# A change to a kernel

A Trainium2 kernel in Tile for eight cores. Each change is traced through the code before it is run; then its result is given, and at the end why.

## The inputs

From the reference program:

~~~python
D_MODEL = 1024
BATCH = 1
SEQ = 512
DEPTH = 2
N_A_LAYERS = DEPTH // 2
N_B_LAYERS = DEPTH - N_A_LAYERS
SSM_EXPAND = 2
D_INNER = SSM_EXPAND * D_MODEL
SSM_HEAD_DIM = 64
SSM_HEADS = D_INNER // SSM_HEAD_DIM
SSM_GROUPS = 4
SSM_HEADS_PER_GROUP = SSM_HEADS // SSM_GROUPS
SSM_STATE = 128
SSM_CONV = 4
SSM_CHUNK = 128
SSM_CONV_DIM = D_INNER + 2 * SSM_GROUPS * SSM_STATE
SSM_IN_DIM = D_INNER + SSM_CONV_DIM + SSM_HEADS
ATT_HEAD_DIM = 64
ATT_HEADS = D_MODEL // (2 * ATT_HEAD_DIM)
ATT_V_DIM = 2 * ATT_HEAD_DIM
ATT_BLOCK = 128
K_DIM = ATT_HEADS * 2 * ATT_HEAD_DIM
V_TOTAL = ATT_HEADS * ATT_V_DIM
NUM_BUCKETS = 32
MAX_DISTANCE = 128
FFN_DIM = 256 * ((8 * D_MODEL // 3 + 255) // 256)
FFN_CONV = 3
EPS = 1e-6
kernel_name = 'yoco_mamba2_diffattn_convffn'
~~~

The reference program's inputs, by name, type and shape, before any split over the cores:

~~~text
x: bfloat16 [1, 512, 1024]
ssm_ln_g: bfloat16 [1, 1024]
ssm_in_w: bfloat16 [1, 1024, 5152]
ssm_conv_w: bfloat16 [1, 4, 3072]
ssm_conv_b: bfloat16 [1, 3072]
ssm_dt_bias: bfloat16 [1, 32]
ssm_a_log: bfloat16 [1, 32]
ssm_d: bfloat16 [1, 32]
ssm_norm_g: bfloat16 [1, 2048]
ssm_out_w: bfloat16 [1, 2048, 1024]
kv_ln_g: bfloat16 [1024]
kv_w: bfloat16 [1024, 2048]
k_norm_g: bfloat16 [64]
rel_bias: bfloat16 [32, 8]
attn_ln_g: bfloat16 [1, 1024]
q_w: bfloat16 [1, 1024, 1024]
q_norm_g: bfloat16 [1, 64]
lam_vecs: bfloat16 [1, 4, 64]
subln_g: bfloat16 [1, 128]
attn_out_w: bfloat16 [1, 1024, 1024]
ffn_ln_g: bfloat16 [2, 1024]
ffn_up_w: bfloat16 [2, 1024, 5632]
ffn_conv_w: bfloat16 [2, 3, 5632]
ffn_conv_b: bfloat16 [2, 5632]
ffn_down_w: bfloat16 [2, 2816, 1024]
~~~

## The kernel

This version passes the check below.

~~~python
import math
import numpy as np
import concourse.bass as bass
import concourse.tile as tile
from concourse import mybir
BF = mybir.dt.bfloat16
H = mybir.dt.float16
F32 = mybir.dt.float32
I32 = mybir.dt.int32
A = mybir.ActivationFunctionType
M = mybir.AluOpType
X = mybir.AxisListType.X
C8 = ("core_a", "core_b", "hbm")
GROUPS = [list(range(8))]
EPS = 1e-6
LAM_INIT = 0.8 - 0.6 * math.exp(-0.3)
MAGIC = float(0x5F3759DF)
NEG = -30000.0
NCH = 2
TC = 512 // NCH
TS = TC // 8
NB = TC // 128
FT = [(0, 128), (128, 128), (256, 96)]
def input_shard_spec():
    return {
        "ssm_out_w": (None, C8, None),
        "ssm_norm_g": (None, C8),
        "ssm_dt_bias": (None, C8),
        "ssm_a_log": (None, C8),
        "ssm_d": (None, C8),
        "rel_bias": (None, C8),
        "q_w": (None, None, C8),
        "attn_out_w": (None, C8, None),
        "ffn_down_w": (None, C8, None),
    }
def _bucket(dist):
    n = np.maximum(dist, 0)
    nf = np.maximum(n, 1).astype(np.float32)
    large = 16 + (np.log(nf / np.float32(16)) / np.float32(math.log(8.0)) * np.float32(16)).astype(np.int32)
    return np.where(n < 16, n, np.minimum(large, 31))
def _constants():
    i = np.arange(128)
    ident = np.eye(128, dtype=np.float16)
    triu = (i[:, None] <= i[None, :]).astype(np.float16)
    maskgt = (i[:, None] > i[None, :]).astype(np.float16)
    ones = np.ones((128, 128), np.float16)
    blk = (i[:, None] // 64 == i[None, :] // 64).astype(np.float16)
    c16 = np.concatenate([ident, triu, maskgt, ones, blk], axis=1)
    m = np.arange(384)
    dist = 255 - m
    oh = np.zeros((32, 384), np.float16)
    oh[_bucket(dist), m] += 1
    oh[31, :] -= 1
    oh[:, dist < 0] = 0
    rowmask = np.where(dist < 0, NEG, 0.0).astype(np.float16)
    pad = np.zeros((128, 768), np.float16)
    pad[:32, :384] = oh
    pad[:, 384:] = rowmask[None]
    return np.concatenate([c16, pad], axis=1)
def kernel(tc: tile.TileContext, ins: dict, outs: list) -> None:
    nc = tc.nc
    V, S, P, T = nc.vector, nc.scalar, nc.gpsimd, nc.tensor
    E = mybir.EngineType
    out = outs[0]
    pid = nc.sync.partition_id()
    cdram = nc.inline_tensor(_constants(), name="kconst")
    with tc.sbuf_pool(name="wt", bufs=1) as wp, tc.sbuf_pool(name="wk", bufs=2) as kp, tc.psum_pool(
        name="ps", bufs=1
    ) as pp, tc.tile_pool(name="dr", bufs=1, space=bass.MemoryType.DRAM) as dp, tc.manual_schedule(
        engines={E.PE, E.DVE, E.Activation, E.SP}
    ):
        def mm(name):
            return pp.tile([128, 512], F32, name=name, tag="mm", bufs=4)
        def sx(name, shape=(128, 512), dtype=F32):
            return pp.tile(list(shape), dtype, name=name, tag="sx", bufs=4)
        def bc(ap, shape):
            return ap.to_broadcast(shape)
        def wload(dst, src):
            nc.sync.dma_start(out=dst, in_=src.rearrange("(k p) c -> p k c", p=128))
        xt = wp.tile([NCH * TS, 1024], BF, name="xt")
        nc.sync.dma_start(
            out=xt[:], in_=ins["x"][0].rearrange("(c r t) d -> r c t d", c=NCH, r=8)[bass.ds(pid, 1)].rearrange(
                "o c t d -> (o c) t d"
            )
        )
        kc = wp.tile([128, 1408], H, name="kc")
        nc.scalar.dma_start(out=kc[:, 0:640], in_=cdram[:, 0:640])
        ident, triu, maskgt, ones, blk = (kc[:, j * 128:(j + 1) * 128] for j in range(5))
        onehot, rowmask = kc[0:32, 640:1024], kc[:, 1024:1408]
        g0t = wp.tile([8, 128], BF, name="g0t")
        nc.scalar.dma_start(out=g0t[:], in_=ins["ssm_ln_g"][0].rearrange("(k p) -> k p", p=128))
        win = wp.tile([128, 8, 772], BF, name="win")
        gpo = (pid // 2) * 128
        ssm_in = ins["ssm_in_w"][0]
        pr = wp.tile([128, 704], BF, name="pr")
        V.memset(pr[:], 0.0)
        epst = wp.tile([128, 1], F32, name="epst")
        V.memset(epst[:], EPS)
        cw, cb = ins["ssm_conv_w"][0], ins["ssm_conv_b"]
        bv = wp.tile([128, 12], BF, name="bv")
        for j, nm in enumerate(("ssm_dt_bias", "ssm_a_log", "ssm_d")):
            P.dma_start(out=bv[:, 4 * j:4 * j + 4], in_=ins[nm][0:1, :].to_broadcast([128, 4]))
        gt = wp.tile([37, 128], BF, name="gt")
        def grow(r0, n, src):
            P.dma_start(out=gt[r0:r0 + n, :], in_=src)
        grow(0, 16, ins["ffn_ln_g"].rearrange("l (k p) -> (l k) p", p=128))
        grow(32, 2, ins["ssm_norm_g"][0].rearrange("(k p) -> k p", p=128))
        grow(16, 8, ins["kv_ln_g"][:].rearrange("(k p) -> k p", p=128))
        grow(24, 8, ins["attn_ln_g"][0].rearrange("(k p) -> k p", p=128))
        grow(34, 1, ins["subln_g"][:, :])
        for h in range(2):
            P.dma_start(out=gt[35:36, 64 * h:64 * h + 64], in_=ins["q_norm_g"][0:1, :])
            P.dma_start(out=gt[36:37, 64 * h:64 * h + 64], in_=ins["k_norm_g"][:].unsqueeze(0))
        wload(win[:, :, 768:772], ssm_in[:, bass.ds(pid * 4 + 5120, 4)])
        wload(win[:, :, 512:640], ssm_in[:, bass.ds(gpo + 4096, 128)])
        for q, n, src in ((0, 4, cw), (4, 1, cb)):
            nc.sync.dma_start(
                out=pr[q:q + n, 352:608].rearrange("k (h c) -> k h c", h=2),
                in_=src[:, 2048:3072].rearrange("k (h c) -> k h c", h=2)[:, :, bass.ds(gpo, 128)],
            )
            nc.sync.dma_start(out=pr[q:q + n, 0:256], in_=src[:, bass.ds(pid * 256, 256)])
        wload(win[:, :, 640:768], ssm_in[:, bass.ds(gpo + 4608, 128)])
        wload(win[:, :, 256:512], ssm_in[:, bass.ds(pid * 256 + 2048, 256)])
        gate_n = [0]
        def gate(ap):
            gate_n[0] += 1
            t = wp.tile([1, 16], H, name=f"gate{gate_n[0]}")
            nc.sync.dma_start(out=t[:], in_=ap)
        wup, wdn = [None, None], [None, None]
        def load_ffn(l):
            u = wp.tile([128, 8, 704], BF, name=f"wup{l}")
            for h in range(2):
                wload(u[:, :, 352 * h:352 * h + 352], ins["ffn_up_w"][l][:, bass.ds(pid * 352 + 2816 * h, 352)])
            d = wp.tile([128, 3, 1024], BF, name=f"wdn{l}")
            dw = ins["ffn_down_w"][l]
            nc.sync.dma_start(out=d[:, 0:2, :], in_=dw[0:256, :].rearrange("(k p) c -> p k c", p=128))
            nc.sync.dma_start(out=d[0:96, 2, :], in_=dw[256:352, :])
            wup[l] = u
            wdn[l] = d
        wout = wp.tile([128, 2, 1024], BF, name="wout")
        wqkvh = wp.tile([128, 8, 384], H, name="wqkvh")
        wouth = wp.tile([128, 2, 1024], H, name="wouth")
        wo = wp.tile([128, 1024], BF, name="wo")
        lv = wp.tile([128, 4, 64], BF, name="lv")
        rb = wp.tile([32, 1], BF, name="rb")
        idb = wp.tile([128, 128], BF, name="idb")
        V.tensor_copy(idb[:], ident)
        S.preload_act_table_set("natural_log_exp_and_others")
        spare = []
        def fill(n=1):
            for _ in range(min(n, len(spare))):
                spare.pop(0)()
        pend = []
        def flush():
            while pend:
                pend.pop(0)()
        def table(name):
            S.preload_act_table_set(name)
        LNEXP, SILU = "natural_log_exp_and_others", "silu_and_others"
        def rsqrt(v, shape, name):
            y = kp.tile(shape, F32, name=name + "y")
            a = kp.tile(shape, F32, name=name + "a")
            V.tensor_scalar(y[:].bitcast(I32), v.bitcast(I32), -0.5, MAGIC, M.mult, M.add)
            for _ in range(2):
                V.tensor_tensor(a[:], y[:], y[:], M.mult)
                V.scalar_tensor_tensor(a[:], a[:], -0.5, v, M.mult, M.mult)
                V.scalar_tensor_tensor(y[:], a[:], 1.5, y[:], M.add, M.mult)
                flush()
            return y
        def rsqrt_act(v, shape, name, dtype=F32, **kw):
            y = kp.tile(shape, F32, name=name + "l", bufs=1)
            S.activation(y[:], v, A.Ln, **kw)
            z = kp.tile(shape, dtype, name=name + "e", bufs=1)
            S.activation(z[:], y[:], A.Exp, scale=-0.5)
            return z
        g0p = sx("g0p", (128, 8), BF)
        T.transpose(g0p[:], g0t[:], idb[0:8, 0:8])
        g0 = wp.tile([128, 8], F32, name="g0")
        V.tensor_copy(g0[:], g0p[:])
        xp = sx("xp", (128, 8, NCH * TS), BF)
        for k in range(8):
            T.transpose(xp[:, k, :], xt[:, k * 128:(k + 1) * 128], idb[0:NCH * TS, 0:NCH * TS])
        xres = [wp.tile([128, 8, TS], F32, name=f"xres{c}") for c in range(NCH)]
        xalls = [None] * NCH
        xgs = [None] * NCH
        sqs = [None] * NCH
        def norm1(c, gain):
            xr = xres[c]
            sq = kp.tile([128, 8, TS], BF, name="sq")
            S.activation(sq[:], xr[:], A.Square)
            xg = xr
            if gain is not None:
                xg = kp.tile([128, 8, TS], F32, name="xg")
                P.tensor_tensor(xg[:], xr[:], bc(gain.unsqueeze(2), [128, 8, TS]), M.mult)
            sqs[c], xgs[c] = sq, xg
        def norm2(c, act=False):
            sq, xg = sqs[c], xgs[c]
            ss = sx("ss")
            for k in range(8):
                T.matmul(ss[:, :TS], ones, sq[:, k, :], start=k == 0, stop=k == 7)
            if act:
                r = rsqrt_act(ss[:, :TS], [128, TS], "nr", bias=epst[:], scale=1.0 / 1024)
            else:
                v = kp.tile([128, TS], F32, name="nv")
                V.tensor_scalar(v[:], ss[:, :TS], 1.0 / 1024, EPS, M.mult, M.add)
                r = rsqrt(v[:], [128, TS], "nr")
            xh = kp.tile([128, 8, TS], H, name="xh")
            V.tensor_tensor(xh[:], xg[:], bc(r[:].unsqueeze(1), [128, 8, TS]), M.mult)
            xall = kp.tile([128, 8, 8, TS], H, name="xall")
            with tc.collective(replica_groups=GROUPS, shared_outs=[xall[:]], sems=1, stream=c) as cc:
                inc = cc.remote_dma_broadcast_einops(
                    xall[:].rearrange("p r k t -> p r (k t)"),
                    xh[:].rearrange("p k t -> p (k t)"),
                    remote_sem=cc.sems[0],
                    repeat="R p f -> S p R f",
                )
                cc.wait_inc(cc.sems[0], inc, acquire=[xall[:]])
            xalls[c] = xall
        recs = [None] * NCH
        def exchange(c, snd, width, dtype):
            rec = kp.tile([128, 8, width], dtype, name="rec", tag="rec")
            with tc.collective(replica_groups=GROUPS, shared_outs=[rec[:]], sems=1, stream=c) as cc:
                inc = cc.remote_dma_broadcast_einops(
                    rec[:], snd[:], remote_sem=cc.sems[0], rearrange="R p S f -> S p R f"
                )
                cc.wait_inc(cc.sems[0], inc, acquire=[rec[:]])
            recs[c] = rec
        def project(snd, lhs, rhs):
            n = len(rhs)
            def part(ps, dd, ks):
                for j in range(2):
                    for k in ks:
                        T.matmul(ps[:, j * TC:(j + 1) * TC], lhs(k, 2 * dd + j), rhs[k], start=k == 0, stop=k == n - 1)
            def put(eng, ps, dd, j0, j1):
                o = snd[:, :, (2 * dd + j0) * TS:(2 * dd + j1) * TS].rearrange("p s (j t) -> p j s t", t=TS)
                i = ps[:, j0 * TC:j1 * TC].rearrange("p (j s t) -> p j s t", s=8, t=TS)
                if eng is S:
                    S.copy(o, i)
                else:
                    V.tensor_copy(o, i)
            for dd in range(3):
                ps = mm("pj")
                part(ps, dd, range(n))
                put(S, ps, dd, 0, 2)
            for j, eng in ((0, V), (1, S)):
                ps = mm("pj")
                for k in range(n):
                    T.matmul(ps[:, j * TC:(j + 1) * TC], lhs(k, 6 + j), rhs[k], start=k == 0, stop=k == n - 1)
                put(eng, ps, 3, j, j + 1)
        def reduce_add(c, rec):
            sm = sx("sm")
            for r in range(8):
                T.matmul(sm[:, :TC], ident, rec[:, r, 0:TC], start=r == 0, stop=r == 7)
            xr = xres[c][:].rearrange("p k t -> p (k t)")
            V.tensor_tensor(xr, xr, sm[:, :TC], M.add)
        def warm(n):
            ps = sx("warm")
            for _ in range(n):
                T.matmul(ps[:], ident, kc[:, 0:512], start=True, stop=True)
        for c in range(NCH):
            V.tensor_copy(xres[c][:], xp[:, :, c * TS:(c + 1) * TS])
            norm1(c, g0[:])
            norm2(c, act=True)
            warm(4 if c == 0 else 2)
        par = wp.tile([128, 6, 48], F32, name="par")
        pcols = [(0, 128), (128, 128), (256, 96), (352, 128), (480, 128), (608, 96)]
        pssm = [0, 1, 3, 4]
        def params(b, r0, r1):
            o, n = pcols[b]
            tp = sx("tp", (128, 48), BF)
            T.transpose(tp[0:n, 0:r1], pr[0:r1, o:o + n], idb[0:r1, 0:r1])
            V.tensor_copy(par[0:n, b, r0:r1], tp[0:n, r0:r1])
        dsm = wp.tile([128, 18, 128], H, name="dsm")
        bvf = wp.tile([128, 12], F32, name="bvf")
        aneg = wp.tile([128, 4], F32, name="aneg")
        dch = wp.tile([128, 2], F32, name="dch")
        def sdiag(i):
            for k in range(4):
                V.tensor_scalar(dsm[:, 4 * i + k, :], ident, par[:, pssm[i], k:k + 1], None, M.mult)
        def dskip():
            for i in range(2):
                V.tensor_scalar(dsm[:, 16 + i, :], ident, dch[:, i:i + 1], None, M.mult)
        for i in (2, 3, 0, 1):
            params(pssm[i], 0, 5)
        sdiag(2)
        V.tensor_copy(bvf[:], bv[:])
        S.activation(aneg[:], bvf[:, 4:8], A.Exp)
        for j in range(2):
            dv = bvf[64 * j:64 * j + 64, 8:12].rearrange("p (t j) -> p t j", j=2)[:, :, j]
            V.tensor_copy(dch[64 * j:64 * j + 64, :], dv)
        idf = wp.tile([4, 4], F32, name="idf")
        V.tensor_copy(idf[:], ident[0:4, 0:4])
        g = wp.tile([128, 37], F32, name="g")
        dff = wp.tile([128, 36, 128], H, name="dff")
        def gains():
            gp = sx("gp", (128, 38), BF)
            T.transpose(gp[:, 0:37], gt[:], idb[0:37, 0:37])
            V.tensor_copy(g[:], gp[:, 0:37])
        def fold_out():
            for k in range(2):
                V.tensor_scalar(wouth[:, k, :], wout[:, k, :], g[:, 32 + k:33 + k], None, M.mult)
        def fdiag(l, b, k):
            o, n = pcols[b]
            return lambda: V.tensor_scalar(
                dff[0:n, 18 * l + 3 * b + k, 0:n],
                ident[0:n, 0:n],
                par[0:n, b, 32 + 3 * l + k:33 + 3 * l + k],
                None,
                M.mult,
            )
        gate(xalls[0][0:1, 7, 7, 0:16])
        wload(win[:, :, 0:256], ssm_in[:, bass.ds(pid * 256, 256)])
        nc.sync.dma_start(out=wout[:], in_=ins["ssm_out_w"][0].rearrange("(k p) c -> p k c", p=128))
        load_ffn(0)
        for q, n, src in (
            (32, 6, ins["ffn_conv_w"].rearrange("l k c -> (l k) c")),
            (38, 2, ins["ffn_conv_b"]),
        ):
            nc.sync.dma_start(
                out=pr[q:q + n, :].rearrange("k (h c) -> k h c", h=2),
                in_=src.rearrange("k (h c) -> k h c", h=2)[:, :, bass.ds(pid * 352, 352)],
            )
        sue = wp.tile([128, 4, 3 + 512], H, name="sue")
        V.memset(sue[:, :, 0:3], 0.0)
        sxb = wp.tile([128, 4, 512], H, name="sxb")
        dt = wp.tile([128, 4, 4], F32, name="dt")
        a16 = wp.tile([128, 4, 4], H, name="a16")
        st32 = wp.tile([128, 4, 64], F32, name="st32")
        st16 = wp.tile([128, 4, 64], H, name="st16")
        dec = wp.tile([128, 4, 4, 128], H, name="dec")
        ebc = wp.tile([128, 4, 4, 128], H, name="ebc")
        wde = wp.tile([128, 4, 4], F32, name="wde")
        dtw = [None] * NCH
        def steps(c):
            dq = sx("dq")
            for k in range(8):
                T.matmul(dq[0:4, :TC], win[:, k, 768:772], xalls[c][:, :, k, :], start=k == 0, stop=k == 7)
            dqs = kp.tile([4, TC], F32, name="dqs")
            V.tensor_copy(dqs[:], dq[0:4, :TC])
            dtw[c] = dqs
        def steps2(c):
            dqs = dtw[c]
            w = sx("dtw")
            bl = slice(c * NB, c * NB + NB)
            for b in range(NB):
                T.transpose(w[:, 4 * b:4 * b + 4], dqs[:, b * 128:b * 128 + 128], idf[:])
            shp = [128, NB, 4]
            d = kp.tile(shp, F32, name="dtr")
            V.tensor_tensor(
                d[:],
                w[:, 0:4 * NB].rearrange("p (n h) -> p n h", h=4),
                bc(bvf[:, 0:4].unsqueeze(1), shp),
                M.add,
            )
            na = kp.tile(shp, F32, name="dna")
            V.scalar_tensor_tensor(na[:], d[:], -1.0, d[:], M.mult, M.min)
            S.activation(na[:], na[:], A.Exp)
            S.activation(na[:], na[:], A.Ln, bias=1.0)
            V.scalar_tensor_tensor(dt[:, bl, :], d[:], 0.0, na[:], M.max, M.add)
            V.scalar_tensor_tensor(a16[:, bl, :], dt[:, bl, :], -1.0, bc(aneg[:].unsqueeze(1), shp), M.mult, M.mult)
            dtw[c] = w
        ams = [None] * 4
        def decay0(n):
            am = kp.tile([128, 4, 128], H, name="am")
            V.tensor_tensor(
                am[:],
                bc(maskgt.unsqueeze(1), [128, 4, 128]),
                bc(a16[:, n, :].unsqueeze(2), [128, 4, 128]),
                M.mult,
            )
            ams[n] = am
        def decay(n):
            am = ams[n]
            eb = sx("eb")
            for h in range(4):
                T.matmul(eb[:, h * 128:h * 128 + 128], bc(a16[:, n, h:h + 1], [128, 128]), triu, start=True, stop=True)
            S.activation(ebc[:, n].rearrange("p h l -> p (h l)"), eb[:], A.Exp)
            sg = sx("sg")
            for h in range(4):
                T.matmul(sg[:, h * 128:h * 128 + 128], am[:, h, :], triu, start=True, stop=True)
            S.activation(dec[:, n].rearrange("p h l -> p (h l)"), sg[:], A.Exp)
            w, b = dtw[n // NB], n % NB
            T.matmul(w[:, 16 + 4 * b:20 + 4 * b], maskgt, a16[:, n, :], start=True, stop=True)
        def decay2(c):
            bl = slice(c * NB, c * NB + NB)
            wv = wde[:, bl, :].rearrange("p n h -> p (n h)")
            S.activation(wv, dtw[c][:, 16:16 + 4 * NB], A.Exp)
            V.tensor_tensor(wde[:, bl, :], wde[:, bl, :], dt[:, bl, :], M.mult)
        def mamba(c):
            xall = xalls[c]
            t0 = c * TC
            def inproj(c0):
                ps = mm("ip")
                for k in range(8):
                    T.matmul(ps[:, :TC], win[:, k, c0:c0 + 128], xall[:, :, k, :], start=k == 0, stop=k == 7)
                return ps
            def pre(i):
                ps = inproj(256 + 128 * i)
                S.copy(sue[:, i, 3 + t0:3 + t0 + TC], ps[:, :TC])
            def conv(i):
                cv = mm("cv")
                for k in range(4):
                    T.matmul(cv[:, :TC], dsm[:, 4 * i + k, :], sue[:, i, t0 + k:t0 + k + TC], start=k == 0, stop=k == 3)
                S.activation(sxb[:, i, t0:t0 + TC], cv[:, :TC], A.Silu, bias=par[:, pssm[i], 4:5])
            gz = kp.tile([128, 2, TC], H, name="gz")
            if c == 0:
                steps(0)
                sdiag(3)
                pre(2)
                steps2(0)
                steps(1)
                decay0(0)
                decay0(1)
                pre(3)
                decay(0)
                steps2(1)
                pre(0)
                decay(1)
                decay0(2)
                decay0(3)
                sdiag(0)
                decay2(0)
                pre(1)
                decay(2)
                sdiag(1)
                dskip()
                decay(3)
                decay2(1)
                z0 = inproj(0)
                z1 = inproj(128)
                table(SILU)
                gains()
                fold_out()
            else:
                pre(2)
                pre(3)
                table(LNEXP)
                yield
                pre(0)
                pre(1)
                yield
                table(SILU)
                z0 = inproj(0)
                z1 = inproj(128)
            conv(2)
            conv(3)
            for i, ps in enumerate((z0, z1)):
                S.activation(gz[:, i, :], ps[:, :TC], A.Silu)
            yield
            mts = []
            for b in range(NB):
                n = c * NB + b
                tl = slice(n * 128, n * 128 + 128)
                cb_ = sx("cb")
                T.matmul(cb_[:, 0:128], sxb[:, 2, tl], sxb[:, 3, tl], start=True, stop=True)
                cbm = kp.tile([128, 128], H, name="cbm")
                V.tensor_tensor(cbm[:], cb_[:, 0:128], triu, M.mult)
                mt = kp.tile([128, 4, 128], H, name="mt")
                V.tensor_tensor(mt[:], dec[:, n], bc(cbm[:].unsqueeze(1), [128, 4, 128]), M.mult)
                mts.append(mt)
            conv(0)
            conv(1)
            if c == 0:
                for b in range(6):
                    params(b, 32, 40)
            yield
            y2 = kp.tile([128, 2, TC], H, name="y2")
            xs = []
            for b in range(NB):
                n = c * NB + b
                tl = slice(n * 128, n * 128 + 128)
                xtk = sx("xtk", (128, 3, 128), H)
                for j in (2, 0, 1):
                    T.transpose(xtk[:, j, :], sxb[:, j, tl], ident)
                xts = kp.tile([128, 3, 128], H, name="xts")
                S.copy(xts[:], xtk[:])
                xv = xts[:, 0:2, :].rearrange("p j (q d) -> p (j q) d", d=64)
                xw = cx = None
                bt = xts[:, 2, :]
                if n < 3:
                    xw = kp.tile([128, 4, 64], H, name="xw")
                    V.tensor_tensor(xw[:], xv, bc(wde[:, n, :].unsqueeze(2), [128, 4, 64]), M.mult)
                xdt = kp.tile([128, 4, 64], H, name="xdt")
                V.tensor_tensor(xdt[:], xv, bc(dt[:, n, :].unsqueeze(2), [128, 4, 64]), M.mult)
                if n > 0:
                    cx = kp.tile([128, 4, 128], H, name="cx")
                    V.tensor_tensor(cx[:], ebc[:, n], bc(sxb[:, 3, tl].unsqueeze(1), [128, 4, 128]), M.mult)
                xs.append((xw, bt, xdt, cx))
            yield
            def update(n, sv):
                if n == 0:
                    S.copy(st16[:], sv)
                    V.tensor_copy(st32[:], sv)
                else:
                    V.tensor_tensor(st32[:], st32[:], bc(ebc[:, n, :, 127:128], [128, 4, 64]), M.mult)
                    V.tensor_tensor(st32[:], st32[:], sv, M.add)
                    V.tensor_copy(st16[:], st32[:])
            for b in range(NB):
                n = c * NB + b
                tl = slice(n * 128, n * 128 + 128)
                xw, bt, xdt, cx = xs[b]
                sv = None
                if n < 3:
                    sps = sx("sps")
                    T.matmul(sps[:, 0:256], bt, xw[:].rearrange("p h d -> p (h d)"), start=True, stop=True)
                    sv = sps[:, 0:256].rearrange("p (h d) -> p h d", h=4)
                yps = mm("yps")
                for h in range(4):
                    yo = yps[64 * (h % 2):64 * (h % 2) + 64, (h // 2) * 128:(h // 2) * 128 + 128]
                    T.matmul(yo, dsm[:, 16 + h // 2, 64 * (h % 2):64 * (h % 2) + 64], sxb[:, h // 2, tl], start=True, stop=False)
                    T.matmul(yo, xdt[:, h, :], mts[b][:, h, :], start=False, stop=n == 0)
                    if n > 0:
                        T.matmul(yo, st16[:, h, :], cx[:, h, :], start=False, stop=True)
                if n in (0, 2):
                    update(n, sv)
                def gated():
                    V.tensor_tensor(
                        y2[:, :, b * 128:b * 128 + 128],
                        yps[:, 0:256].rearrange("p (i l) -> p i l", i=2),
                        gz[:, :, b * 128:b * 128 + 128],
                        M.mult,
                    )
                if n == 3:
                    pend.append(gated)
                else:
                    gated()
                if n == 1:
                    update(n, sv)
                yield
            flush()
            ysq = kp.tile([128, 2, TC], BF, name="ysq")
            S.activation(ysq[:], y2[:], A.Square)
            W = TC + 2 * TS
            sndi = kp.tile([128, 8, W // 2], I32, name="sndm", tag="snd")
            snd = sndi[:].bitcast(H)
            project(snd, lambda k, d: wouth[:, k, d * 128:d * 128 + 128], [y2[:, 0, :], y2[:, 1, :]])
            ssy = sx("ssy")
            for i in range(2):
                T.matmul(ssy[:, :TC], ones, ysq[:, i, :], start=i == 0, stop=i == 1)
            V.tensor_copy(sndi[:, :, TC // 2:W // 2].bitcast(F32), ssy[:, :TC].rearrange("p (s t) -> p s t", s=8))
            exchange(c, sndi, W // 2, I32)
        g16s = [None] * NCH
        def group_scale(c):
            W = TC + 2 * TS
            reci = recs[c]
            rec = reci[:].bitcast(H)
            rs = reci[:, :, TC // 2:W // 2].bitcast(F32).rearrange("p (g j) t -> p g j t", j=2)
            gv = kp.tile([128, 4, TS], F32, name="gv")
            V.tensor_tensor(gv[:], rs[:, :, 0, :], rs[:, :, 1, :], M.add)
            g16 = rsqrt_act(gv[:], [128, 4, TS], "gr", H, bias=epst[:], scale=1.0 / 512)
            rs2 = kp.tile([128, 8, TC], H, name="rs2", tag="rs2", bufs=1)
            for r in range(8):
                V.tensor_tensor(
                    rs2[:, r, :].rearrange("p (k t) -> p k t", k=8),
                    rec[:, r, 0:TC].rearrange("p (k t) -> p k t", k=8),
                    bc(g16[:, r // 2, :].unsqueeze(1), [128, 8, TS]),
                    M.mult,
                )
            recs[c] = rs2
        fue = [None, None]
        def ffn(l, c):
            xall = xalls[c]
            t0 = c * TC
            pbi = 38 + l
            if c == 0:
                fue[l] = wp.tile([128, 6, 2 + 512], H, name=f"fue{l}", tag="fue")
                V.memset(fue[l][:, :, 0:2], 0.0)
            ue = fue[l]
            hid = kp.tile([128, 3, TC], H, name="hid")
            def up(m):
                o, n = FT[m]
                ps = mm("up")
                for j in range(2):
                    for k in range(8):
                        T.matmul(
                            ps[0:n, j * TC:(j + 1) * TC],
                            wup[l][:, k, 352 * j + o:352 * j + o + n],
                            xall[:, :, k, :],
                            start=k == 0,
                            stop=k == 7,
                        )
                uv = ue[0:n, :, 2 + t0:2 + t0 + TC].rearrange("p (j m) t -> p j m t", j=2)[:, :, m, :]
                S.copy(uv, ps[0:n, :].rearrange("p (j t) -> p j t", j=2))
            def conv(m):
                o, n = FT[m]
                cv = mm("fcv")
                for j in range(2):
                    b = m + 3 * j
                    for k in range(3):
                        T.matmul(
                            cv[0:n, j * TC:(j + 1) * TC],
                            dff[0:n, 18 * l + 3 * b + k, 0:n],
                            ue[0:n, b, t0 + k:t0 + k + TC],
                            start=k == 0,
                            stop=k == 2,
                        )
                sg = kp.tile([128, TC], H, name="fsg", bufs=3)
                S.activation(sg[0:n, :], cv[0:n, 0:TC], A.Silu, bias=par[0:n, m, pbi:pbi + 1])
                def gating():
                    V.scalar_tensor_tensor(
                        hid[0:n, m, :], cv[0:n, TC:2 * TC], par[0:n, m + 3, pbi:pbi + 1], sg[0:n, :], M.add, M.mult
                    )
                if m == 2:
                    pend.append(gating)
                else:
                    gating()
            if l == 0 and c == 0:
                table(LNEXP)
            up(0)
            yield
            up(1)
            yield
            if c == 0:
                table(SILU)
            conv(0)
            yield
            up(2)
            yield
            conv(1)
            yield
            conv(2)
            yield
            flush()
            snd = kp.tile([128, 8, TC], H, name="sndf", tag="snd")
            project(
                snd,
                lambda k, d: wdn[l][0:FT[k][1], k, d * 128:d * 128 + 128],
                [hid[0:n, m, :] for m, (o, n) in enumerate(FT)],
            )
            exchange(c, snd, TC, H)
        kT = wp.tile([128, 512], H, name="kT")
        vt = wp.tile([128, 4, 128], H, name="vt")
        lam = wp.tile([128, 1], F32, name="lam")
        sgl = wp.tile([128, 1], F32, name="sgl")
        qkgc = wp.tile([128, 1], F32, name="qkgc")
        dbias = wp.tile([128, 256], H, name="dbias")
        lams = wp.tile([128, 2], F32, name="lams")
        wqkv = wp.tile([128, 8, 384], BF, name="wqkv")
        def load_attention():
            wload(wqkv[:, :, 0:128], ins["q_w"][0])
            wload(wqkv[:, :, 128:256], ins["kv_w"][:, bass.ds(pid * 128, 128)])
            wload(wqkv[:, :, 256:384], ins["kv_w"][:, bass.ds(pid * 128 + 1024, 128)])
            nc.sync.dma_start(out=kc[:, 640:1408], in_=cdram[:, 640:1408])
            nc.sync.dma_start(
                out=lv[:].rearrange("p a b -> p (a b)"),
                in_=ins["lam_vecs"][0].rearrange("a b -> (a b)").unsqueeze(0).to_broadcast([128, 256]),
            )
            nc.sync.dma_start(out=rb[:], in_=ins["rel_bias"][:, :])
            nc.sync.dma_start(out=wo[:], in_=ins["attn_out_w"][0])
        def bias_tile():
            rbp = sx("rbp")
            T.matmul(rbp[:, :384], bc(rb[:], [32, 128]), onehot, start=True, stop=True)
            rrow = wp.tile([128, 384], H, name="rrow")
            V.tensor_tensor(rrow[:], rbp[:, :384], rowmask, M.add)
            rdr = dp.tile([128 * 384], H, name="rdr")
            nc.sync.dma_start(out=rdr[:].rearrange("(p f) -> p f", p=128), in_=rrow[:])
            nc.sync.dma_start(
                out=dbias[:], in_=rdr[127:127 + 128 * 383].rearrange("(q w) -> q w", w=383)[:, 0:256]
            )
            V.tensor_scalar(sgl[:], g[:, 34:35], 1.0 - LAM_INIT, None, M.mult)
            V.scalar_tensor_tensor(qkgc[:], g[:, 35:36], 0.125, g[:, 36:37], M.mult, M.mult)
            lamt = wp.tile([128, 2, 64], F32, name="lamt")
            lv2 = lv[:].rearrange("p (a b) d -> p a b d", b=2)
            V.tensor_tensor(lamt[:], lv2[:, :, 0, :], lv2[:, :, 1, :], M.mult)
            V.tensor_reduce(lams[:], lamt[:], X, M.add)
        def fold_qkv(k, a, b, gi):
            return lambda: V.tensor_scalar(wqkvh[:, k, a:b], wqkv[:, k, a:b], g[:, gi + k:gi + k + 1], None, M.mult)
        def attention(c):
            xall = xalls[c]
            def chan(dst, o):
                for k in range(8):
                    T.matmul(dst, wqkvh[:, k, o:o + 128], xall[:, :, k, :], start=k == 0, stop=k == 7)
            if c == 0:
                table(LNEXP)
            ps = mm("qk")
            chan(ps[:, 0:TC], 0)
            chan(ps[:, TC:2 * TC], 128)
            sq = kp.tile([128, 2 * TC], BF, name="qsq")
            S.activation(sq[:], ps[:], A.Square)
            if c == 0:
                lame = wp.tile([128, 2], F32, name="lame")
                S.activation(lame[:], lams[:], A.Exp)
                V.tensor_tensor(lam[:], lame[:, 1:2], lame[:, 0:1], M.subtract)
                V.tensor_scalar(lam[:], lam[:], -LAM_INIT, None, M.add)
            pv = mm("pv")
            chan(pv[:, 0:TC], 256)
            yield
            ssq = sx("ssq")
            T.matmul(ssq[:], blk, sq[:], start=True, stop=True)
            r = rsqrt_act(ssq[:], [128, 2 * TC], "qr", bias=epst[:], scale=1.0 / 64)
            vv = kp.tile([128, TC], H, name="vv")
            V.tensor_copy(vv[:], pv[:, 0:TC])
            vp = sx("vp", (128, 2, 128), H)
            for b in range(NB):
                T.transpose(vp[:, b, :], vv[:, b * 128:b * 128 + 128], ident)
            S.copy(vt[:, c * NB:c * NB + NB, :], vp[:])
            V.tensor_tensor(kT[:, c * TC:(c + 1) * TC], ps[:, TC:2 * TC], r[:, TC:2 * TC], M.mult)
            qT = kp.tile([128, TC], H, name="qT")
            V.scalar_tensor_tensor(qT[:], ps[:, 0:TC], qkgc[:], r[:, 0:TC], M.mult, M.mult)
            yield
            es, ds = [], []
            for b in range(NB):
                n = c * NB + b
                w = (n + 1) * 128
                for j in range(2):
                    lg = mm("lg")
                    h = slice(64 * j, 64 * j + 64)
                    T.matmul(lg[:, 0:w], qT[h, b * 128:b * 128 + 128], kT[h, 0:w], start=True, stop=False)
                    bw = min(w, 256)
                    T.matmul(lg[:, w - bw:w], ident, dbias[:, 256 - bw:256], start=False, stop=True)
                    mx = kp.tile([128, 1], F32, name="mx", bufs=4)
                    V.tensor_reduce(mx[:], lg[:, 0:w], X, M.max, negate=True)
                    e = kp.tile([128, 512], H, name="e", bufs=4)
                    s = kp.tile([128, 1], F32, name="s", bufs=4)
                    S.activation(e[:, 0:w], lg[:, 0:w], A.Exp, bias=mx[:], accum_out=s[:])
                    es.append(e)
                    ds.append(s)
            yield
            op = sx("op")
            for b in range(NB):
                n = c * NB + b
                dg = kp.tile([128, 2, 128], H, name="dg")
                for j in range(2):
                    s = ds[2 * b + j]
                    V.reciprocal(s[:], s[:])
                    if j == 0:
                        V.tensor_scalar(dg[:, j, :], ident, s[:], None, M.mult)
                    else:
                        V.tensor_scalar(dg[:, j, :], ident, s[:], lam[:], M.mult, M.mult)
                pt = sx("pt")
                for k in range(n + 1):
                    for j in range(2):
                        T.matmul(
                            pt[:, k * 128:k * 128 + 128],
                            es[2 * b + j][:, k * 128:k * 128 + 128],
                            dg[:, j, :],
                            start=j == 0,
                            stop=j == 1,
                        )
                pts = kp.tile([128, 512], H, name="pts")
                w = (n + 1) * 128
                if b == 0:
                    S.copy(pts[:, 0:w], pt[:, 0:w])
                else:
                    h = w // 2
                    S.copy(pts[:, 0:h], pt[:, 0:h])
                    V.tensor_copy(pts[:, h:w], pt[:, h:w])
                yield
                for k in range(n + 1):
                    T.matmul(
                        op[:, b * 128:b * 128 + 128], vt[:, k, :], pts[:, k * 128:k * 128 + 128], start=k == 0, stop=k == n
                    )
            osq = kp.tile([128, TC], BF, name="osq")
            S.activation(osq[:], op[:, 0:TC], A.Square)
            yield
            oss = sx("oss")
            T.matmul(oss[:, 0:TC], ones, osq[:], start=True, stop=True)
            ro = rsqrt_act(oss[:, 0:TC], [128, TC], "ro", bias=epst[:], scale=1.0 / 128)
            oT = kp.tile([128, TC], H, name="oT")
            V.scalar_tensor_tensor(oT[:], op[:, 0:TC], sgl[:], ro[:], M.mult, M.mult)
            yield
            snd = kp.tile([128, 8, TC], H, name="snda", tag="snd")
            project(snd, lambda k, d: wo[:, d * 128:d * 128 + 128], [oT[:]])
            exchange(c, snd, TC, H)
        def final(c):
            rec = recs[c]
            sm = sx("sm")
            for r in range(8):
                T.matmul(sm[:, :TC], ident, rec[:, r, 0:TC], start=r == 0, stop=r == 7)
            xb = kp.tile([128, 8 * TS], BF, name="xb")
            V.tensor_tensor(xb[:], xres[c][:].rearrange("p k t -> p (k t)"), sm[:, :TC], M.add)
            xpt = sx("xpt", (128, 2, 128), BF)
            for k in range(8):
                q = k // 2
                T.transpose(xpt[TS * q:TS * q + TS, k % 2, :], xb[:, k * TS:(k + 1) * TS], idb[:])
            fo = kp.tile([128, 256], BF, name="fo")
            V.tensor_copy(fo[:], xpt[:].rearrange("p k d -> p (k d)"))
            fin = kp.tile([128, 8, 256], BF, name="fin", tag="xall")
            with tc.collective(replica_groups=GROUPS, shared_outs=[fin[:]], sems=1, stream=c) as cc:
                inc = cc.remote_dma_broadcast_einops(fin[:], fo[:], remote_sem=cc.sems[0], repeat="R p f -> S p R f")
                cc.wait_inc(cc.sems[0], inc, acquire=[fin[:]])
            for q in range(4):
                (nc.sync, nc.scalar)[q % 2 if c else 0].dma_start(
                    out=out[0, c * TC:(c + 1) * TC, q * 256:(q + 1) * 256].rearrange("(r t) f -> t r f", t=TS),
                    in_=fin[TS * q:TS * q + TS, :, :],
                )
        def run(stage, *hooks):
            i = 0
            for i, _ in enumerate(stage):
                for at, call in hooks:
                    if at == i:
                        call()
        def resid(c, gain):
            def go():
                reduce_add(c, recs[c])
                norm1(c, gain)
            return go
        def after(c, act=False):
            return lambda: norm2(c, act)
        def seq(*calls):
            def go():
                for f in calls:
                    f()
            return go
        g1, g3 = g[:, 0:8], g[:, 8:16]
        load_attention()
        spare += [fdiag(0, b, k) for b in (0, 3, 1, 4, 2, 5) for k in range(3)]
        run(mamba(0), (4, lambda: fill(6)))
        gate(recs[0].bitcast(H)[0:1, 7, 0:16])
        load_ffn(1)
        run(
            mamba(1),
            (0, lambda: fill(len(spare))),
            (1, lambda: group_scale(0)),
            (3, resid(0, g1)),
            (6, after(0)),
        )
        spare += [fold_qkv(k, a, b, gi) for k in range(8) for a, b, gi in ((0, 128, 24), (128, 384, 16))]
        run(
            ffn(0, 0),
            (0, lambda: fill(4)),
            (1, lambda: group_scale(1)),
            (2, resid(1, g1)),
            (3, after(1)),
        )
        bias_tile()
        att = [None] * NCH
        def begin(c):
            att[c] = attention(c)
            next(att[c])
        run(
            ffn(0, 1),
            (0, resid(0, None)),
            (1, after(0)),
            (2, lambda: fill(len(spare))),
            (5, lambda: begin(0)),
        )
        spare += [fdiag(1, b, k) for b in (0, 3, 1, 4, 2, 5) for k in range(3)]
        run(att[0], (0, lambda: fill(6)), (1, resid(1, None)), (2, after(1, True)), (4, lambda: fill(4)))
        f1 = ffn(1, 0)
        run(
            attention(1),
            (0, lambda: fill(4)),
            (1, resid(0, g3)),
            (2, after(0, True)),
            (3, lambda: fill(len(spare))),
            (4, lambda: next(f1)),
            (5, lambda: next(f1)),
        )
        run(f1, (1, resid(1, g3)), (2, after(1)))
        run(ffn(1, 1), (4, lambda: final(0)))
        final(1)
~~~

## The check

Each version is built for the chip and then run in the instruction-level simulator with its race detector on. The run must end, and the outputs must be finite and agree with the reference within bounds. A version can fail by a data race, a semaphore race, a deadlock, NaN or inf, wrong values, a read of memory that it has not written, or a refusal by the build. The simulator fills memory that was never written with NaN and refuses most reads of bytes that still belong to an earlier tile. Tile gives a tile its slot at its first write; tiles of one tag take their slots in the order in which the code first writes them, while other ready work may be reordered; a deadlock over slots is found when the kernel is built.

## Change 1, to the kernel above

~~~diff
--- before.py
+++ after.py
@@ -101,16 +101,11 @@
         for j, nm in enumerate(("ssm_dt_bias", "ssm_a_log", "ssm_d")):
             P.dma_start(out=bv[:, 4 * j:4 * j + 4], in_=ins[nm][0:1, :].to_broadcast([128, 4]))
         gt = wp.tile([37, 128], BF, name="gt")
-        def grow(r0, n, src):
-            P.dma_start(out=gt[r0:r0 + n, :], in_=src)
+        V.memset(gt[:], 0.0)
+        def grow(r0, n, src, eng=P):
+            eng.dma_start(out=gt[r0:r0 + n, :], in_=src)
+        grow(32, 2, ins["ssm_norm_g"][0].rearrange("(k p) -> k p", p=128))
         grow(0, 16, ins["ffn_ln_g"].rearrange("l (k p) -> (l k) p", p=128))
-        grow(32, 2, ins["ssm_norm_g"][0].rearrange("(k p) -> k p", p=128))
-        grow(16, 8, ins["kv_ln_g"][:].rearrange("(k p) -> k p", p=128))
-        grow(24, 8, ins["attn_ln_g"][0].rearrange("(k p) -> k p", p=128))
-        grow(34, 1, ins["subln_g"][:, :])
-        for h in range(2):
-            P.dma_start(out=gt[35:36, 64 * h:64 * h + 64], in_=ins["q_norm_g"][0:1, :])
-            P.dma_start(out=gt[36:37, 64 * h:64 * h + 64], in_=ins["k_norm_g"][:].unsqueeze(0))
         wload(win[:, :, 768:772], ssm_in[:, bass.ds(pid * 4 + 5120, 4)])
         wload(win[:, :, 512:640], ssm_in[:, bass.ds(gpo + 4096, 128)])
         for q, n, src in ((0, 4, cw), (4, 1, cb)):
@@ -151,9 +146,10 @@
             for _ in range(min(n, len(spare))):
                 spare.pop(0)()
         pend = []
-        def flush():
-            while pend:
+        def flush(n=99):
+            while pend and n > 0:
                 pend.pop(0)()
+                n -= 1
         def table(name):
             S.preload_act_table_set(name)
         LNEXP, SILU = "natural_log_exp_and_others", "silu_and_others"
@@ -165,7 +161,7 @@
                 V.tensor_tensor(a[:], y[:], y[:], M.mult)
                 V.scalar_tensor_tensor(a[:], a[:], -0.5, v, M.mult, M.mult)
                 V.scalar_tensor_tensor(y[:], a[:], 1.5, y[:], M.add, M.mult)
-                flush()
+                flush(1)
             return y
         def rsqrt_act(v, shape, name, dtype=F32, **kw):
             y = kp.tile(shape, F32, name=name + "l", bufs=1)
@@ -184,20 +180,26 @@
         xalls = [None] * NCH
         xgs = [None] * NCH
         sqs = [None] * NCH
-        def norm1(c, gain):
+        sss = [None] * NCH
+        def norm1(c, gain, eng=P):
             xr = xres[c]
             sq = kp.tile([128, 8, TS], BF, name="sq")
             S.activation(sq[:], xr[:], A.Square)
             xg = xr
             if gain is not None:
                 xg = kp.tile([128, 8, TS], F32, name="xg")
-                P.tensor_tensor(xg[:], xr[:], bc(gain.unsqueeze(2), [128, 8, TS]), M.mult)
+                eng.tensor_tensor(xg[:], xr[:], bc(gain.unsqueeze(2), [128, 8, TS]), M.mult)
             sqs[c], xgs[c] = sq, xg
         def norm2(c, act=False):
-            sq, xg = sqs[c], xgs[c]
+            sq = sqs[c]
             ss = sx("ss")
             for k in range(8):
                 T.matmul(ss[:, :TS], ones, sq[:, k, :], start=k == 0, stop=k == 7)
+            sss[c] = ss
+            if act:
+                norm3(c, True)
+        def norm3(c, act=False):
+            ss, xg = sss[c], xgs[c]
             if act:
                 r = rsqrt_act(ss[:, :TS], [128, TS], "nr", bias=epst[:], scale=1.0 / 1024)
             else:
@@ -225,7 +227,7 @@
                 )
                 cc.wait_inc(cc.sems[0], inc, acquire=[rec[:]])
             recs[c] = rec
-        def project(snd, lhs, rhs):
+        def project(snd, lhs, rhs, mid=None):
             n = len(rhs)
             def part(ps, dd, ks):
                 for j in range(2):
@@ -242,6 +244,8 @@
                 ps = mm("pj")
                 part(ps, dd, range(n))
                 put(S, ps, dd, 0, 2)
+            if mid:
+                mid()
             for j, eng in ((0, V), (1, S)):
                 ps = mm("pj")
                 for k in range(n):
@@ -259,7 +263,7 @@
                 T.matmul(ps[:], ident, kc[:, 0:512], start=True, stop=True)
         for c in range(NCH):
             V.tensor_copy(xres[c][:], xp[:, :, c * TS:(c + 1) * TS])
-            norm1(c, g0[:])
+            norm1(c, g0[:], V)
             norm2(c, act=True)
             warm(4 if c == 0 else 2)
         par = wp.tile([128, 6, 48], F32, name="par")
@@ -292,10 +296,10 @@
         V.tensor_copy(idf[:], ident[0:4, 0:4])
         g = wp.tile([128, 37], F32, name="g")
         dff = wp.tile([128, 36, 128], H, name="dff")
-        def gains():
+        def gains(a, b):
             gp = sx("gp", (128, 38), BF)
             T.transpose(gp[:, 0:37], gt[:], idb[0:37, 0:37])
-            V.tensor_copy(g[:], gp[:, 0:37])
+            V.tensor_copy(g[:, a:b], gp[:, a:b])
         def fold_out():
             for k in range(2):
                 V.tensor_scalar(wouth[:, k, :], wout[:, k, :], g[:, 32 + k:33 + k], None, M.mult)
@@ -429,7 +433,8 @@
                 z0 = inproj(0)
                 z1 = inproj(128)
                 table(SILU)
-                gains()
+                gains(0, 16)
+                gains(32, 34)
                 fold_out()
             else:
                 pre(2)
@@ -442,11 +447,14 @@
                 table(SILU)
                 z0 = inproj(0)
                 z1 = inproj(128)
+            yield
             conv(2)
             conv(3)
             for i, ps in enumerate((z0, z1)):
                 S.activation(gz[:, i, :], ps[:, :TC], A.Silu)
             yield
+            conv(0)
+            conv(1)
             mts = []
             for b in range(NB):
                 n = c * NB + b
@@ -454,16 +462,17 @@
                 cb_ = sx("cb")
                 T.matmul(cb_[:, 0:128], sxb[:, 2, tl], sxb[:, 3, tl], start=True, stop=True)
                 cbm = kp.tile([128, 128], H, name="cbm")
-                V.tensor_tensor(cbm[:], cb_[:, 0:128], triu, M.mult)
                 mt = kp.tile([128, 4, 128], H, name="mt")
-                V.tensor_tensor(mt[:], dec[:, n], bc(cbm[:].unsqueeze(1), [128, 4, 128]), M.mult)
                 mts.append(mt)
-            conv(0)
-            conv(1)
+                def masked(n=n, cb_=cb_, cbm=cbm, mt=mt):
+                    V.tensor_tensor(cbm[:], cb_[:, 0:128], triu, M.mult)
+                    V.tensor_tensor(mt[:], dec[:, n], bc(cbm[:].unsqueeze(1), [128, 4, 128]), M.mult)
+                pend.append(masked)
             if c == 0:
                 for b in range(6):
                     params(b, 32, 40)
             yield
+            flush()
             y2 = kp.tile([128, 2, TC], H, name="y2")
             xs = []
             for b in range(NB):
@@ -533,11 +542,12 @@
             W = TC + 2 * TS
             sndi = kp.tile([128, 8, W // 2], I32, name="sndm", tag="snd")
             snd = sndi[:].bitcast(H)
-            project(snd, lambda k, d: wouth[:, k, d * 128:d * 128 + 128], [y2[:, 0, :], y2[:, 1, :]])
-            ssy = sx("ssy")
-            for i in range(2):
-                T.matmul(ssy[:, :TC], ones, ysq[:, i, :], start=i == 0, stop=i == 1)
-            V.tensor_copy(sndi[:, :, TC // 2:W // 2].bitcast(F32), ssy[:, :TC].rearrange("p (s t) -> p s t", s=8))
+            def squares():
+                ssy = sx("ssy")
+                for i in range(2):
+                    T.matmul(ssy[:, :TC], ones, ysq[:, i, :], start=i == 0, stop=i == 1)
+                V.tensor_copy(sndi[:, :, TC // 2:W // 2].bitcast(F32), ssy[:, :TC].rearrange("p (s t) -> p s t", s=8))
+            project(snd, lambda k, d: wouth[:, k, d * 128:d * 128 + 128], [y2[:, 0, :], y2[:, 1, :]], squares)
             exchange(c, sndi, W // 2, I32)
         g16s = [None] * NCH
         def group_scale(c):
@@ -637,6 +647,12 @@
         lams = wp.tile([128, 2], F32, name="lams")
         wqkv = wp.tile([128, 8, 384], BF, name="wqkv")
         def load_attention():
+            grow(16, 8, ins["kv_ln_g"][:].rearrange("(k p) -> k p", p=128), nc.sync)
+            grow(24, 8, ins["attn_ln_g"][0].rearrange("(k p) -> k p", p=128), nc.sync)
+            grow(34, 1, ins["subln_g"][:, :], nc.sync)
+            for h in range(2):
+                nc.sync.dma_start(out=gt[35:36, 64 * h:64 * h + 64], in_=ins["q_norm_g"][0:1, :])
+                nc.sync.dma_start(out=gt[36:37, 64 * h:64 * h + 64], in_=ins["k_norm_g"][:].unsqueeze(0))
             wload(wqkv[:, :, 0:128], ins["q_w"][0])
             wload(wqkv[:, :, 128:256], ins["kv_w"][:, bass.ds(pid * 128, 128)])
             wload(wqkv[:, :, 256:384], ins["kv_w"][:, bass.ds(pid * 128 + 1024, 128)])
@@ -648,6 +664,8 @@
             nc.sync.dma_start(out=rb[:], in_=ins["rel_bias"][:, :])
             nc.sync.dma_start(out=wo[:], in_=ins["attn_out_w"][0])
         def bias_tile():
+            gains(16, 32)
+            gains(34, 37)
             rbp = sx("rbp")
             T.matmul(rbp[:, :384], bc(rb[:], [32, 128]), onehot, start=True, stop=True)
             rrow = wp.tile([128, 384], H, name="rrow")
@@ -795,8 +813,10 @@
                 reduce_add(c, recs[c])
                 norm1(c, gain)
             return go
-        def after(c, act=False):
+        def sums(c, act=False):
             return lambda: norm2(c, act)
+        def after(c):
+            return lambda: norm3(c)
         def seq(*calls):
             def go():
                 for f in calls:
@@ -812,16 +832,17 @@
             mamba(1),
             (0, lambda: fill(len(spare))),
             (1, lambda: group_scale(0)),
-            (3, resid(0, g1)),
-            (6, after(0)),
+            (2, resid(0, g1)),
+            (3, sums(0)),
+            (4, after(0)),
         )
         spare += [fold_qkv(k, a, b, gi) for k in range(8) for a, b, gi in ((0, 128, 24), (128, 384, 16))]
         run(
             ffn(0, 0),
             (0, lambda: fill(4)),
             (1, lambda: group_scale(1)),
-            (2, resid(1, g1)),
-            (3, after(1)),
+            (3, resid(1, g1)),
+            (4, seq(sums(1), after(1))),
         )
         bias_tile()
         att = [None] * NCH
@@ -831,22 +852,22 @@
         run(
             ffn(0, 1),
             (0, resid(0, None)),
-            (1, after(0)),
+            (1, seq(sums(0), after(0))),
             (2, lambda: fill(len(spare))),
             (5, lambda: begin(0)),
         )
         spare += [fdiag(1, b, k) for b in (0, 3, 1, 4, 2, 5) for k in range(3)]
-        run(att[0], (0, lambda: fill(6)), (1, resid(1, None)), (2, after(1, True)), (4, lambda: fill(4)))
+        run(att[0], (0, lambda: fill(6)), (1, resid(1, None)), (2, sums(1, True)), (4, lambda: fill(4)))
         f1 = ffn(1, 0)
         run(
             attention(1),
             (0, lambda: fill(4)),
             (1, resid(0, g3)),
-            (2, after(0, True)),
+            (2, sums(0, True)),
             (3, lambda: fill(len(spare))),
             (4, lambda: next(f1)),
             (5, lambda: next(f1)),
         )
-        run(f1, (1, resid(1, g3)), (2, after(1)))
+        run(f1, (1, resid(1, g3)), (2, seq(sums(1), after(1))))
         run(ffn(1, 1), (4, lambda: final(0)))
         final(1)
~~~

### Trace

1. Hunks in diff order.
   - `gt` gets a VectorE memset. `grow` gains `eng`. On the GpSimd queue only rows 32-33 and 0-15 stay; rows 16-31 and 34-36 leave.
   - `flush(n=99)` is bounded, and `rsqrt` calls `flush(1)`.
   - `norm1` takes an engine. `norm2` splits into `norm2` (sums, tag `sx`) and `norm3` (root, `xh`, `xall`, collective); `sss` holds the sums tile.
   - `project` gets `mid`, called after the third `pj`.
   - The two initial norms multiply on VectorE.
   - `gains(a, b)` copies columns a to b of the transpose into `g`.
   - `mamba(0)` calls `gains(0, 16)` and `gains(32, 34)`.
   - `mamba` gets a new yield before `conv(2)`, `conv(0)`/`conv(1)` move ahead of `cb`, and `masked` closures go into `pend`, flushed after the next yield.
   - The sum of squares becomes `squares`, passed as `mid`.
   - `load_attention` loads the missing `gt` rows on SP.
   - `bias_tile` starts with `gains(16, 32)` and `gains(34, 37)`.
   - `sums`, `after` and the hook indices change.

2. `gt` rows: the memset covers partitions 0-36 in bf16. The DMAs after it overlap it, so Tile orders them behind it. `load_attention()` is traced before `run(mamba(0), ...)`, so the first transpose of `gt[:]` also follows all the SP row loads. Every row is real data by then, and the wait is on SP work that needs only the first gather, ahead of it at `gate(xalls[0]...)`. Nothing in `load_attention` depends on `mamba(0)`, so no cycle appears.

3. `norm1(c, g0[:], V)`: both operands are fp32 in SBUF at partition 0, and VectorE may do this. `g0` is written by `V.tensor_copy(g0[:], g0p[:])` earlier. Closed.

4. Yields of `mamba(0)` are now: 0 before `conv(2)`, 1 after `gz`, 2 after `params`, 3 after `xs`, 4 and 5 in the chunk loop. Hook 4, `fill(6)`, runs `fdiag(0, ...)`, which reads `par` columns 32 and up. `params(b, 32, 40)` wrote them before yield 2, so that read is covered.

5. Can deferred `masked` starve tag `sx` (4 slots)? In `mamba(0)` two `cb_` tiles stay live while six `tp` tiles pass. Slots come from the free pool, so `tp2` can take the slot of `tp0` once `V.tensor_copy(par...)` has read it. With two slots left, the six go through alternately, and `flush()` then releases the `cb_` pair. The earlier holder `dtw` was last read in `decay2(1)`, already issued.

6. In `mamba(1)` the yields are 0, 1, 2 (new), 3 after `gz`, 4 after `cb`, 5, 6, 7. `group_scale(0)` at 1 runs Ln and Exp under `table(LNEXP)`, before `table(SILU)`. `resid(0, g1)` at 2 reads `rs2`. `sums(0)` at 3 writes `ss`, then two `cb_` follow: three of four `sx` slots. `after(0)` at 4 reads `ss`, and its `rsqrt` calls `flush(1)` twice, which runs both `masked`. The default arguments `n=n, cb_=cb_, cbm=cbm, mt=mt` bind the right trip, and `mts` is read only later.

7. `mm` slots at the new yield: `z0` and `z1` stay live and `cv` for 2 and 3 bring the count to four. The hook there uses `sx` only. `conv(0)` and `conv(1)` take slots after the `cv` and `z` readers on ScalarE. `gated` for n == 3 is flushed by the `flush()` right after the last yield, with b still 1.

8. `squares`: `ysq` is written by ScalarE before `project`, and `ssy` goes to the last columns of `sndi`, disjoint from `put`'s. `exchange` comes after both. Closed.

9. New partial writes of `g`: who writes columns 16-31 before the first read? `gains(0, 16)` and `gains(32, 34)` in `mamba(0)` fill 0-15 and 32-33. Columns 16-31 are filled only by `gains(16, 32)` inside `bias_tile`. The readers are `fold_qkv`: `V.tensor_scalar(wqkvh[:, k, a:b], wqkv[:, k, a:b], g[:, gi + k:gi + k + 1], ...)` with gi of 24 or 16.

10. When does the first `fold_qkv` run? `spare` held 18 `fdiag(0)`: `fill(6)` in `mamba(0)` takes 6, and `fill(len(spare))` at hook 0 of `mamba(1)` takes 12. It is then empty. `spare += [fold_qkv(...)]` adds 16, and `run(ffn(0, 0), (0, lambda: fill(4)), ...)` pops four at yield 0: k=0 with `g[:, 24]` and `g[:, 16]`, k=1 with `g[:, 25]` and `g[:, 17]`. `bias_tile()` stands after that whole `run`.

11. Could scheduling or dependencies repair this? VectorE is among the `manual_schedule` engines, so its program order stands, and the later write of `g` only gains a write-after-read edge. `g` is one `wt` tile with a single slot and no other writer. The four reads therefore see never-written bytes, NaN in the simulator. `wqkvh` for k=0 and 1 is then spoiled, and with it every q, k and v product.

12. Remaining places: `bias_tile` reads `g[:, 34:37]` after its own `gains(34, 37)`. `g1` and `g3` (0-15) and `fold_out` (32-33) are filled by then. The other 12 `fold_qkv` run at hook 2 of `ffn(0, 1)`, after `bias_tile`. In `ffn(0, 0)`, `group_scale(1)` at 1 precedes `table(SILU)`, and `norm3` at 4 finds `pend` empty. No further fault.

13. Weighing: the one fault is certain on every schedule. Four VectorE scalar operands in `g` columns 16, 17, 24 and 25 are read during `ffn(0, 0)`, before their only writer. NaN would follow in the attention output, but the root met first is the read of unwritten memory. The forecast is a failure of that kind.

Verdict before the run: it reads memory that it has not written, or goes out of bounds (chance of passing: 3 in 100).

### Result

The version read memory that it had not written, or went out of bounds.

~~~text
concourse.bass_interp.WorkerFailure: Worker process crashed during simulation: 1 (exit code 1), 2 (exit code 1), 3 (exit code 1), 4 (exit code 1), 5 (exit code 1), 6 (exit code 1), 7 (exit code 1), 8 (exit code 1)
Worker 1 raised RuntimeError: Attempt to read data for sbuf tensor g_247 (id: 42) accessed memory that's uninitialized
(The other workers' errors are in this exception's `raised`, and on stderr.)
~~~

## Trying a fix

Steps 9 to 11 of the trace found this fault. The tensor `g_247` in the message is the tile `g`; of its uninitialized columns, 24, 16, 25 and 17 are those that the four `fold_qkv` of `fill(4)` read. A repair can run `gains(16, 32)` before that `run`.

~~~diff
--- before.py
+++ after.py
@@ -665,5 +665,4 @@
             nc.sync.dma_start(out=wo[:], in_=ins["attn_out_w"][0])
         def bias_tile():
-            gains(16, 32)
             gains(34, 37)
             rbp = sx("rbp")
@@ -837,4 +836,5 @@
             (4, after(0)),
         )
+        gains(16, 32)
         spare += [fold_qkv(k, a, b, gi) for k in range(8) for a, b, gi in ((0, 128, 24), (128, 384, 16))]
         run(
~~~

Columns 16 to 31 of `g` are now written on VectorE ahead of all sixteen `fold_qkv`, and `bias_tile` still fills 34 to 36 before reading them. The `gp` tile takes one of four `sx` slots when `mamba(1)` has issued the readers of its own, so no slot cycle is seen. The `gt` rows are loaded on SP long before. The remaining risk is a later fault in the deferred `masked` closures or the moved collectives, which the crash may have hidden. Chance of passing: 88 in 100.

The patched version passed the check.

The run confirms that with `gains(16, 32)` ahead of the `spare +=` line the whole check ends cleanly; the patched version was not run on a chip. The patch cures the fault. It gives up the placement of that one copy after `ffn(0, 0)`; `gains(34, 37)` stays in `bias_tile`, before its readers. The code shows no other place to mend.

## Why change 1 failed

The rule is in the code and the message: bytes of `g` must be written before any instruction reads them. Before the change `gains()` in `mamba(0)` copied all 37 columns, which protected every later `fold_qkv`.

On a chip (not run) the multiply would take whatever bytes SBUF held, so two of the eight `wqkvh` slices would be scaled by garbage: real harm.

The trace in hindsight. The forecast was right, and by the true cause. Steps 9 and 10 decided it, and both hold: the writer of columns 16-31 was found in `bias_tile`, and `spare` was counted down to empty before `fill(4)`. The words "no other writer" in step 11 hold only for columns 16-31: `gains(0, 16)`, `gains(32, 34)` and `gains(34, 37)` write other columns of `g`.

The failing run reached simulation, so the slot question of step 5 is settled as far as the build goes. That `masked`, `squares` and the moved hooks pass the check is supported by the patched version, which keeps them. The trace named no second fault and the runs showed none. No step rested on left-out lines.

To carry over. When one full write of a tile is split into column ranges written at different places, list every reader's columns, deferred closures included, and check that each closure is popped after the write of its range.
